# A change to a kernel

A Trainium2 kernel in raw Bass. Each change is traced through the code before it is run; then its result is given, and at the end why.

## The inputs

From the reference program:

~~~python
D_MODEL = 2048
BATCH = 1
SEQ = 256
DEPTH = 1
N_HEADS = 8
HEAD_DIM = 128
ATTN_DIM = N_HEADS * HEAD_DIM
IDX_HEADS = 16
IDX_DIM = 64
TOPK_MAX = 256
Q_BLOCK = 128
NUM_BUCKETS = 32
MAX_DISTANCE = 128
CONV_CH = 1024
CONV_WIDTH = 31
D_FF = 5632
FFN_RES_WEIGHT = 0.5
EPS = 1e-6
IN_SPLITS = (ATTN_DIM,
             ATTN_DIM,
             ATTN_DIM,
             IDX_HEADS * IDX_DIM,
             IDX_DIM,
             IDX_HEADS,
             2 * CONV_CH,
             2 * D_MODEL)
IN_DIM = int(sum(IN_SPLITS))
IN_OFFSETS = tuple(int(o) for o in np.cumsum(IN_SPLITS)[:-1])
kernel_name = "hybrid_dsa_conformer_gated_macaron"
_drawn_inputs = setup_inputs
def setup_inputs(seed: int = 0) -> dict:
    key = jax.random.key(seed)
    ks = iter(jax.random.split(key, 32))
    f32 = jnp.float32
    def w(shape, fan_in):
        return jax.random.normal(next(ks), (DEPTH,) + shape, f32) * fan_in ** -0.5
    def gain(n):
        return 1.0 + 0.05 * jax.random.normal(next(ks), (DEPTH, n), f32)
    def small(n, s=0.02):
        return s * jax.random.normal(next(ks), (DEPTH, n), f32)
    x = jax.random.normal(next(ks), (BATCH, SEQ, D_MODEL), f32)
    rel_bias = 0.5 * jax.random.normal(next(ks), (NUM_BUCKETS, N_HEADS), f32)
    return {
        "x": x,
        "rel_bias": rel_bias,
        "ffn1_pre_g": gain(D_MODEL),
        "ffn1_wg": w((D_MODEL, D_FF), D_MODEL),
        "ffn1_wu": w((D_MODEL, D_FF), D_MODEL),
        "ffn1_wd": w((D_FF, D_MODEL), D_FF),
        "ffn1_post_g": gain(D_MODEL),
        "mix_pre_g": gain(D_MODEL),
        "w_in": w((D_MODEL, IN_DIM), D_MODEL),
        "b_gate": small(2 * D_MODEL, 0.1),
        "w_o": w((ATTN_DIM, D_MODEL), ATTN_DIM),
        "conv_dw": w((CONV_WIDTH, CONV_CH), CONV_WIDTH),
        "conv_dw_b": small(CONV_CH),
        "conv_ln_g": gain(CONV_CH),
        "conv_ln_b": small(CONV_CH),
        "w_pw2": w((CONV_CH, D_MODEL), CONV_CH),
        "w_out": w((D_MODEL, D_MODEL), D_MODEL),
        "mix_post_g": gain(D_MODEL),
        "ffn2_pre_g": gain(D_MODEL),
        "ffn2_wg": w((D_MODEL, D_FF), D_MODEL),
        "ffn2_wu": w((D_MODEL, D_FF), D_MODEL),
        "ffn2_wd": w((D_FF, D_MODEL), D_FF),
        "ffn2_post_g": gain(D_MODEL),
    }
def setup_inputs(seed=0):
    import zlib
    import numpy as np
    out = dict(_drawn_inputs(seed))
    spreads = {}
    factors = {'conv_ln_b': 4.273, 'ffn2_post_g': 3.581}
    for name, (base, spread) in spreads.items():
        noise = np.random.default_rng([zlib.crc32(name.encode()), seed]).standard_normal(out[name].shape)
        drawn = base * np.exp(spread * noise) if base else spread * noise
        out[name] = __import__('jax').numpy.asarray(drawn.astype(out[name].dtype))
    for name, factor in factors.items():
        out[name] = (out[name] * factor).astype(out[name].dtype)
    return out
~~~

## The kernel

This version passes the check below. Parts that the changes do not touch are left out, as marked.

~~~python
import numpy as np
import concourse.bass as bass
from concourse import mybir
from contextlib import ExitStack
P = 128
D = 2048
SEQ = 256
TT = SEQ // P
KT = D // P
FF = 5632
FT = FF // P
CW = 512
EPS = 1e-6
HEADS, HD = 8, 128
IH, IDIM = 16, 64
# ... lines 16 to 35 left out
GLU_AT = KI_AT + IDIM + IH
GATE_AT = GLU_AT + 2 * CONV
NSMALL = IDIM + IH
# ... lines 39 to 84 left out
def build(nc, x, rel_bias, f1_wg, f1_wu, f1_wd, f1_post, w_in, b_gate, w_o, conv_dw,
# ... lines 86 to 90 left out
    with ctx:
# ... lines 92 to 157 left out
        qi_t, o_qi = sb("qi_t", [P, IH // 2, SEQ])
        ki_t, _ = sb("ki_t", [P, 2, SEQ])
# ... lines 160 to 182 left out
        relu_d, _ = sb("relu_d", [P, 2, 2 * SEQ], over=o_sg)
# ... lines 184 to 191 left out
        banks = ctx.enter_context(nc.psum_tensor("banks", [P, 8, CW], f32))
        acc = banks[:].rearrange("p (b t) n -> p b t n", t=TT)
        msc = banks[:, 4:8, :]
        blocks = msc.rearrange("p b (c t) -> p (b c) t", t=SEQ)
        def spare_blocks(group):
            return banks[:, 4 * group + M6:4 * group + M7 + 1, :].rearrange("p b (c t) -> p (b c) t", t=SEQ)
        kiwi = msc[0:NSMALL, 1, 0:SEQ]
# ... lines 199 to 241 left out
        dots_ready, relu_ready, score_added, score_masked, sel_ready, mask_ready = (
            sem("dots_ready"), sem("relu_ready"), sem("score_added"), sem("score_masked"),
# ... lines 244 to 454 left out
        def _(act):
# ... lines 456 to 691 left out
            def sigmoid_glu(i):
                buf = produced(f"gt{i}")
                if i:
                    act.wait_ge(glu_ready, 1)
                else:
                    act.wait_ge(zeros_ready, 3)
                for t in range(TT):
                    ins = nc.scalar.activation(sg[:, t, :], acc[:, buf, t, :], ACT.Sigmoid, scale=stat[:, RSTD + t:RSTD + t + 1])
                ins.then_inc(acc_free[buf], 1)
            def evict_tr(i, dst, src):
                act.wait_ge(tr_psum, i + 1)
                nc.scalar.activation(dst, src, ACT.Copy).then_inc(tr_evicted, 1)
            def half(i):
                return blocks[:, KB * (i % 2):KB * (i % 2) + KB, :]
            def sigmoid_gate(name, t_out):
                _, _, buf, freed = MIX[name]
                act.wait_ge(acc_free[buf], freed + 1)
                nc.scalar.activation(t_out, t_out, ACT.Sigmoid).then_inc(gate_ready, 1)
            def small_out(i):
                act.wait_ge(tr_psum, i + 1)
                for t in range(TT):
                    src = half(i)[:, 0, t * P:t * P + NSMALL]
                    for a in range(2):
                        nc.scalar.activation(ki_pad[:, t, a, IDIM * a:IDIM * (a + 1)], src[:, 0:IDIM], ACT.Copy,
                                             scale=stat[:, RSTD + t:RSTD + t + 1])
                    ins = nc.scalar.activation(small[:, t, :], src, ACT.Copy, scale=stat[:, RSTD + t:RSTD + t + 1])
                ins.then_inc(tr_evicted, 1)
            ffn(0)
            start_phase(1, lambda j: hi_in("a0", j))
            for t in range(TT):
                hi_in("gt0", t)
                row_squares(1, t)
            span("gt0", TT, 8)
            for j in range(4):
                hi_in("kiwi", j, 4, NSMALL)
            sigmoid_glu(0)
            span("a1", 0, 2)
            evict_tr(0, dwt[:], msc[:, 0, 0:CT * TAPS].rearrange("p (c w) -> p c w", w=TAPS))
            evict_tr(1, rel_rows[:], msc[0:HEADS, 2, 0:RELS])
            span("a1", 2, 4)
            produced("kiwi")
            nc.scalar.activation(small_t[:], kiwi, ACT.Copy).then_inc(kiwi_evicted, 1)
            span("a1", 4, 7)
            act.wait_ge(zeros_ready, 3)
            evict_tr(2, conv_in[:, 0:KB, PAD:PAD + SEQ], half(2))
            span("a1", 7, 8)
            span("gt1", 0, 1)
            small_out(3)
            span("gt1", 1, 8)
            span("qk0", 0, 1)
            evict_tr(4, ki_t[:], half(4)[:, 0:2, :])
            span("qk0", 1, 4)
            sigmoid_glu(1)
            span("qk0", 4, 8)
            span("qk1", 0, 3)
            evict_tr(5, conv_in[:, KB:2 * KB, PAD:PAD + SEQ], half(5))
            span("qk1", 3, 4)
            to_nat("qk0", 6)
            dsts = [qi_t, qi_t, q_t, q_t, k_t, k_t]
            names = [f"qk{i}" for i in range(6)] + ["v0", "v1"]
            for i in range(6):
                if i < 5:
                    span(names[i + 1], 4, 8)
                    span(names[i + 2], 0, 2)
                    evict_tr(6 + i, dsts[i][:, KB * (i % 2):KB * (i % 2) + KB, :], half(6 + i))
                    span(names[i + 2], 2, 4)
                    to_nat(names[i + 1], 7 + i)
                else:
                    span("v0", 4, 8)
                    span("v1", 0, 2)
                    evict_tr(6 + i, dsts[i][:, KB:2 * KB, :], half(6 + i))
                    span("v1", 2, 4)
            def to_v(i):
                buf = produced(f"v{i}")
                for t in range(TT):
                    ins = nc.scalar.activation(v_n[:, t, i * CW:(i + 1) * CW], acc[:, buf, t, :], ACT.Copy,
                                               scale=stat[:, RSTD + t:RSTD + t + 1])
                ins.then_inc(acc_free[buf], 1)
            def relu(u):
                n = SEQ if u % 2 == 0 else P
# ... lines 772 to 778 stand in the diff
            span("gc0", 0, 4)
            to_v(1)
            for j in range(4, 8):
                hi_in("gc0", j)
                if j >= 6:
                    relu(j - 6)
            for j in range(8):
                hi_in("gc1", j)
                relu(2 + j)
                if j == 2:
                    act.wait_ge(ln_centred, 1)
                    nc.scalar.activation(squares[:], conv_out[:], ACT.Square).then_inc(ln_squares, 1)
                if j == 6:
                    sigmoid_gate("gc0", gconv[:, 0])
            for j in range(8):
                hi_in("gc2", j)
                if j < 6:
                    relu(10 + j)
                if j == 1:
                    act.wait_ge(ln_var, 1)
                    nc.scalar.activation(ln_rstd[:], ln_rstd[:], ACT.Sqrt).then_inc(ln_std, 1)
                if j == 4:
                    act.wait_ge(ln_scaled, 1)
                if j in (4, 5):
                    for c in range(KB * (j - 4), KB * (j - 3)):
                        ins = nc.scalar.activation(conv_out[:, c, :], conv_out[:, c, :], ACT.Silu,
                                                   scale=vec[:, LNG + c:LNG + c + 1], bias=vec[:, LNB + c:LNB + c + 1])
                if j == 5:
                    ins.then_inc(convf_ready, 1)
                if j == 7:
                    act.wait_ge(convf_ready, 1)
                    nc.scalar.activation(conv_hi[:], conv_out[:], ACT.Copy).then_inc(convhi_ready, 1)
            for j in range(8):
                hi_in("gc3", j)
                if j == 1:
                    sigmoid_gate("gc1", gconv[:, 1])
                if j == 6:
                    sigmoid_gate("gc2", gconv[:, 2])
            def attend(k):
                if 0 <= k - 2 < HEADS:
                    act.wait_ge(pt_psum, k - 1)
                    if k - 2 >= 2:
                        act.wait_ge(pv_psum, k - 3)
                    nc.scalar.activation(p_t[:, k % 2, :], msc[:, 2, 0:SPAN], ACT.Copy).then_inc(pt_ready, 1)
                if 0 <= k - 3 < HEADS:
                    act.wait_ge(pv_psum, k - 2)
                    nc.scalar.activation(attn_hi[:, k - 3, :], msc[:, 3, SEQ * ((k - 3) % 2):SEQ * ((k - 3) % 2) + SEQ],
                                         ACT.Copy).then_inc(athi_ready, 1)
            def exponentials(k):
                if k < HEADS:
                    lg, s = logit[k % 2], k % 2 * 2
                    act.wait_ge(max_ready, k + 1)
                    nc.scalar.activation(lg[:, 0:SEQ], lg[:, 0:SEQ], ACT.Exp, bias=stat[:, NMX + s:NMX + s + 1],
                                         accum_out=stat[:, RSUM + s:RSUM + s + 1])
                    nc.scalar.activation(lg[:, SEQ:SPAN], lg[:, SEQ:SPAN], ACT.Exp, bias=stat[:, NMX + s + 1:NMX + s + 2],
                                         accum_out=stat[:, RSUM + s + 1:RSUM + s + 2]).then_inc(exp_ready, 1)
            for g in range(24):
                hi_in(f"pw{g // 4}" if g < 16 else "ga0", g % 4 if g < 16 else g - 16)
                if g == 5:
                    sigmoid_gate("gc3", gconv[:, 3])
                if g % 2 == 1 and g >= 3:
                    attend((g - 3) // 2)
                if g % 2 == 0 and g >= 4:
                    exponentials((g - 4) // 2)
            for i in range(BLK):
                span(f"wo{i}", 0, 4)
                nxt = f"ga{i + 1}" if i < BLK - 1 else "out0"
                span(nxt, 0, 2)
                sigmoid_gate(f"ga{i}", sg[:])
                span(nxt, 2, 8)
                act.wait_ge(mixed_psum, i + 1)
                if i == 0:
                    act.wait_ge(pv_psum, HEADS)
                nc.scalar.activation(mix_hi[:, KB * i:KB * i + KB, :], half(i), ACT.Copy).then_inc(mixhi_ready, 1)
                for k, q in enumerate(OUT_SEVEN):
                    if q // 2 == i:
                        act.wait_ge(outsum_ready, k + 1)
                        nc.scalar.activation(out_hi[:, k], out_sum[:, k], ACT.Copy).then_inc(outhi_ready, 1)
            def hi_out(j):
                n = MIX["out1"][0] + j
# ... lines 859 to 888 left out
        def _(dve):
# ... lines 890 to 1252 left out
            def add_scores(u):
                t, n, at0 = (1, SEQ, 0) if u % 2 == 0 else (0, P, SEQ)
                dve.wait_ge(relu_ready, u + 1)
                for a, dst in ((0, score), (1, work)):
                    d, h = dst[:, at0:at0 + n], u // 2 * 2 + a
                    src, w = relu_d[:, u % 2, a * n:(a + 1) * n], small[:, t, IDIM + h:IDIM + h + 1]
# ... lines 1259 to 1275 left out
            def attend(k):
# ... lines 1277 to 1283 left out
                if 0 <= k - 3 < HEADS:
                    h = k - 3
                    dve.wait_ge(athi_ready, h + 1)
                    nc.vector.tensor_tensor(attn_lo[:, h, :], msc[:, 3, SEQ * (h % 2):SEQ * (h % 2) + SEQ], attn_hi[:, h, :],
                                            ALU.subtract).then_inc(atlo_ready, 1)
                if k < HEADS:
# ... lines 1290 to 1293 left out
                    link(nc.vector.scalar_tensor_tensor(out=lg[:], in0=msc[:, k % 2, 0:SPAN], scalar=float(HD) ** -0.5,
# ... lines 1295 to 1328 left out
            link(nc.vector.tensor_scalar(small[:, :, IDIM:NSMALL], small[:, :, IDIM:NSMALL], float(IH) ** -0.5, None, ALU.mult))
# ... lines 1330 to 1340 left out
            for j in range(8):
                lo_in("gc1", j)
                if j == 1:
                    dve.wait_ge(ln_psum, 1)
                    mu = msc[:, 0:1, 0:SEQ].to_broadcast([P, CT, SEQ])
# ... lines 1346 to 1352 left out
            for j in range(8):
                lo_in("gc2", j)
                if j == 0:
                    dve.wait_ge(ln_psum, 2)
                    nc.vector.tensor_scalar(ln_rstd[:, 0, :], msc[:, 1, 0:SEQ], EPS, None, ALU.add).then_inc(ln_var, 1)
# ... lines 1358 to 1488 left out
        def _(pe):
            def mm(o, a, b, **kw):
                return nc.tensor.matmul(o, a, b, **kw)
            def slab_tile(t, j, ready, buf, hi_, lo_, first, last, kts=SK, width=CW):
# ... lines 1493 to 1495 left out
                for k in range(kts):
                    mm(o, k_tile(hi_, first + k, t), vh[:, k, :], start=first + k == 0, stop=False)
                    mm(o, k_tile(lo_, first + k, t), vh[:, k, :], start=False, stop=False)
                pe.wait_ge(lo_ready, ready)
                for k in range(kts):
                    ins = mm(o, k_tile(hi_, first + k, t), vl[:, k, :], start=False, stop=first + k == last)
                return ins
            def slab(j, ready, buf, hi_, lo_, first, last, kts=SK, width=CW, opening=False):
                vh, vl = slot_view(whi, j % RING, kts, width), slot_view(wlo, j % RING, kts, width)
                for k in range(kts):
# ... lines 1506 to 1511 left out
                    for t in range(TT):
                        mm(o[t], k_tile(hi_, kt, t), vh[:, k, :], start=kt == 0, stop=False)
                    for t in range(TT):
                        mm(o[t], k_tile(lo_, kt, t), vh[:, k, :], start=False, stop=False)
                    if k == 0:
                        pe.wait_ge(lo_ready, ready)
                    for t in range(TT):
                        ins = mm(o[t], k_tile(hi_, kt, t), vl[:, k, :], start=False, stop=kt == last)
# ... lines 1520 to 1565 left out
            def seven_products(seven, ready, g, group, opens, closes, acts, sums, low):
# ... lines 1567 to 1574 left out
                def high(o, x, w, opens=False):
                    mm(o, x[0], w[0], start=opens, stop=False)
                    mm(o, x[1], w[0], start=False, stop=False)
                def low_pass(o, x, w, closes=False):
                    return mm(o, x[0], w[1], start=False, stop=closes)
# ... lines 1580 to 1638 left out
                    else:
                        pe.wait_ge(hidden_ready, SUMMED * f + c)
                    transposed(nat[:], 0, KB, dst=spare_blocks(group)).then_inc(h_psum, 1)
                up0()
                summed_chunks(pe.Fori, summed)
                down0 = base + UP_CHUNKS * UP_SLABS
                def down_slab(n, q, buf):
                    slab(n, down0 + n + 1, buf, h_hi, h_lo, q * SK, FT - 1)
                def quad(half, n, q):
                    if q in SEVEN_OF[half]:
                        i = SEVEN_OF[half].index(q)
                        acts = [[k_tile(t, 2 * q + k, m) for t in (h_hi, h_lo)] for m, k in ((0, 0), (0, 1), (1, 1))]
                        if q in EXTRA:
                            sums = [t[:, EXTRA.index(q)] for t in (extra_hi, extra_lo)]
                            pe.wait_ge(extra_lo_ready, len(EXTRA) * f + EXTRA.index(q) + 1)
                        else:
                            sums = [t[:, i] for t in (down_hi, down_lo)]
                            pe.wait_ge(asumlo_ready, ASUMS * f + len(SEVEN) + i + 1)
                        seven_products(down_seven(f, half, i), down0 + n + 1, n % RING, 1 - half, i == 0,
                                       i == len(SEVEN_OF[half]) - 1, acts, sums, down_wsum_lo)
                    else:
                        for o in range(2):
                            if half == 0 and q == 0 and o:
                                pe.wait_ge(hf_ready, UP_CHUNKS * f + SUMMED)
                            down_slab(n + o, q, 2 * (1 - half) + o)
                for q in range(DOWN_SLABS):
                    if q % 2 == 0:
                        pe.wait_ge(hlo_ready, UP_CHUNKS * f + q // 2 + 1)
                    if q == DOWN_SEVEN[0]:
                        pe.wait_ge(hf_ready, UP_CHUNKS * (f + 1))
                    quad(0, 2 * q, q)
                    if q == 3:
                        hidden_transpose(SUMMED, 0)
                pe.wait_ge(combined, combined_count(f, SUMMED + 1, 2))
                for i, q in enumerate(FRONT):
                    if i == 2:
                        pe.wait_ge(combined, combined_count(f, SUMMED + 1, 5))
                    quad(1, HALF_SLABS + 2 * i, q)
                for k, q in enumerate(REST):
                    down_slab(REST2 + k, q, 0)
                for k, q in enumerate(REST[:-RING]):
                    down_slab(REST3 + k, q, 1)
                def args_of(j):
                    n = REST3 + len(REST) - RING + j
                    return n, down0 + n + 1, 1, h_hi, h_lo, REST[j - RING] * SK, FT - 1
                last_slabs(p + 1, args_of)
            def slabs(name, a, b, hi_=act_hi, lo_=act_lo, kts=SK, width=CW):
                n0, count, buf, freed = MIX[name]
                if a == 0:
                    pe.wait_ge(acc_free[buf], freed)
                def args_of(j):
                    return j, n0 + j + 1, buf, hi_, lo_, j * kts, count * kts - 1, kts, width
                ahead = RING if name == f"out{BLK - 1}" else 0
                for j in range(a, b - ahead):
                    slab(*args_of(j))
                if ahead:
                    pe.wait_ge(combined, OUT_COMBINED + 5)
                    last_slabs(2, lambda j: args_of(count - RING + j))
            def tr(i, emit):
                if i >= 2:
                    pe.wait_ge(tr_evicted, i - 1)
                emit(KB * (i % 2)).then_inc(tr_psum, 1)
            def tr_nat(i):
                tr(i, lambda b0: transposed(nat[:], b0, KB))
            def tr_dw(b0):
                for c in range(CT):
                    ins = nc.tensor.transpose(msc[:, 0, c * TAPS:(c + 1) * TAPS], dw_rows[:, c * P:(c + 1) * P], ident[0:TAPS, 0:TAPS])
                return ins
            def tr_rel(b0):
                return mm(msc[0:HEADS, 2, 0:RELS], relb[:], onehot[:, 0:RELS], start=True, stop=True)
            def tr_small(b0):
                for t in range(TT):
                    ins = nc.tensor.transpose(blocks[:, b0, t * P:t * P + NSMALL], small_t[:, t * P:(t + 1) * P],
                                              ident[0:NSMALL, 0:NSMALL])
                return ins
            def tr_ki(b0):
                pe.wait_ge(tr_evicted, 4)
                for a in range(2):
                    for t in range(TT):
                        ins = nc.tensor.transpose(blocks[:, b0 + a, t * P:(t + 1) * P], ki_pad[:, t, a, :], ident[:])
                return ins
            def dots(u):
# ... lines 1721 to 1728 stand in the diff
            def attend(k):
                if k < HEADS:
                    if k >= 2:
                        pe.wait_ge(max_ready, k - 1)
                    o = msc[:, k % 2, :]
                    mm(o[:, 0:SEQ], q_t[:, k, P:SEQ], k_t[:, k, :], start=True, stop=True)
                    mm(o[:, SEQ:SPAN], q_t[:, k, 0:P], k_t[:, k, 0:P], start=True, stop=True).then_inc(logit_psum, 1)
                if 0 <= k - 2 < HEADS:
                    h, lg = k - 2, logit[k % 2]
                    pe.wait_ge(prob_ready, h + 1)
                    if h:
                        pe.wait_ge(pt_ready, h)
                    nc.tensor.transpose(msc[:, 2, 0:P], lg[:, SEQ:SPAN], ident[:])
                    nc.tensor.transpose(msc[:, 2, P:SEQ], lg[:, 0:P], ident[:])
                    nc.tensor.transpose(msc[:, 2, SEQ:SPAN], lg[:, P:SEQ], ident[:]).then_inc(pt_psum, 1)
                if 0 <= k - 3 < HEADS:
                    h = k - 3
                    pe.wait_ge(pt_ready, h + 1)
                    if h:
                        pe.wait_ge(atlo_ready, h)
                    o = msc[:, 3, SEQ * (h % 2):SEQ * (h % 2) + SEQ]
                    mm(o, v_n[:, 0, h * HD:(h + 1) * HD], p_t[:, h % 2, 0:SEQ], start=True, stop=False)
                    mm(o[:, P:SEQ], v_n[:, 1, h * HD:(h + 1) * HD], p_t[:, h % 2, SEQ:SPAN], start=False,
                       stop=True).then_inc(pv_psum, 1)
            pe.wait_ge(consts_ready, 1)
            for _ in range(WARM):
                mm(msc[:, 3, 0:P], ident[:], ident[:], start=True, stop=True)
            ffn(0)
            pe.wait_ge(acc_free[0], MIX["a0"][3])
            start_phase(1, lambda j: (j, MIX["a0"][0] + j + 1, 0, act_hi, act_lo, j * SK, KT - 1))
            slabs("gt0", 0, 5)
            pe.wait_ge(mixrows_full, 48)
            tr(0, tr_dw)
            tr(1, tr_rel)
            slabs("gt0", 5, 8)
            n0 = MIX["kiwi"][0]
            for j in range(4):
                pe.wait_ge(lo_ready, n0 + j + 1)
                vh, vl = slot_view(whi, j, 4, NSMALL), slot_view(wlo, j, 4, NSMALL)
                for k in range(4):
                    kt, o = 4 * j + k, kiwi.rearrange("m (t n) -> m t n", n=P)
                    th, tl = act_hi[:, kt // 2, :, kt % 2, :], act_lo[:, kt // 2, :, kt % 2, :]
                    mm(o, vh[:, k, :], th, start=kt == 0, stop=False)
                    mm(o, vh[:, k, :], tl, start=False, stop=False)
                    ins = mm(o, vl[:, k, :], th, start=False, stop=kt == KT - 1)
                ins.then_inc(mm_done, 1)
            slabs("a1", 0, 3)
            pe.wait_ge(glu_ready, 1)
            pe.wait_ge(kiwi_evicted, 1)
            tr_nat(2)
            slabs("a1", 3, 5)
            tr(3, tr_small)
            slabs("a1", 5, 8)
            slabs("gt1", 0, 5)
            tr(4, tr_ki)
            slabs("gt1", 5, 8)
            slabs("qk0", 0, 7)
            pe.wait_ge(glu_ready, 2)
            tr_nat(5)
            slabs("qk0", 7, 8)
            names = [f"qk{i}" for i in range(6)] + ["v0", "v1"]
            for i in range(6):
                slabs(names[i + 1], 0, 5)
                pe.wait_ge(acc_free[MIX[names[i]][2]], MIX[names[i]][3] + 1)
                tr_nat(6 + i)
                slabs(names[i + 1], 5, 8)
            slabs("v1", 0, 8)
            for j in range(8):
                slabs("gc0", j, j + 1)
                if j == 5:
                    channel_mean(0)
                if j >= 2:
                    dots(j - 2)
            for j in range(8):
                slabs("gc1", j, j + 1)
                dots(6 + j)
                if j == 4:
                    channel_mean(1)
            slabs("gc2", 0, 1)
            dots(14)
# ... lines 1809 to 1888 left out
~~~

## The check

Each version is built for the chip and then run in the instruction-level simulator with its race detector on. The run must end, and the outputs must be finite and agree with the reference within bounds. A version can fail by a data race, a semaphore race, a deadlock, NaN or inf, wrong values, a read of memory that it has not written, or a refusal by the build. The simulator fills memory that was never written with NaN and refuses most reads of bytes that still belong to an earlier tile. The race detector takes semaphore waits and drains, with what follows from them, as order. Queue order serves between TensorE's matmuls and transposes, except in the row-tile case below; on another engine it does not order a compute instruction's write after an earlier compute instruction's read, whatever the distance. It also counts as data races, when nothing orders them, two engines on one PSUM bank and 32-partition quadrant, reads included; two matmuls from different row tiles of one tiling mode into one bank and quadrant; and two Pool instructions in which different Q7 cores both read or both write the same 16 partitions, the cores being counted from each operand's start partition. A wait on an engine's compute instruction covers its earlier compute instructions. Most reads of SBUF or PSUM bytes last written under another tensor's name are refused, padding included.

## Change 1, to the kernel above

~~~diff
--- before.py
+++ after.py
@@ -772,7 +772,8 @@
                 act.wait_ge(dots_ready, u + 1)
                 if u >= 2:
                     act.wait_ge(score_added, 2 * (u - 1))
-                nc.scalar.activation(relu_d[:, u % 2, 0:2 * n], msc[:, 2 + u % 2, 0:2 * n], ACT.Relu,
+                at0 = u % 2 * SEQ
+                nc.scalar.activation(relu_d[:, u % 2, 0:2 * n].rearrange("p (a n) -> p a n", n=n), msc[:, 2:4, at0:at0 + n], ACT.Relu,
                                      scale=float(IDIM) ** -0.5).then_inc(relu_ready, 1)
             to_v(0)
             span("v1", 4, 8)
@@ -1721,8 +1722,12 @@
                 t, n = (1, SEQ) if u % 2 == 0 else (0, P)
                 if u >= 2:
                     pe.wait_ge(relu_ready, u - 1)
-                mm(msc[:, 2 + u % 2, 0:2 * n], qi_t[:, u // 2, t * P:(t + 1) * P], ki_t[:, :, 0:n],
-                   start=True, stop=True).then_inc(dots_ready, 1)
+                at0 = u % 2 * SEQ
+                for a in range(2):
+                    r = slice(IDIM * a, IDIM * (a + 1))
+                    ins = mm(msc[:, 2 + a, at0:at0 + n], qi_t[r, u // 2, t * P:(t + 1) * P], ki_t[r, a, 0:n],
+                             start=True, stop=True, tile_position=(IDIM * a, 0))
+                ins.then_inc(dots_ready, 1)
             def channel_mean(bank):
                 pe.wait_ge(chan_summed, bank + 1)
                 mm(msc[:, bank, 0:SEQ], mean_w[:], chan[:, bank, :], start=True, stop=True).then_inc(ln_psum, 1)
~~~

### Trace

1. Hunks in order.
 - Hunk 1, ACT `relu(u)`: the source moves from one bank, `msc[:, 2 + u % 2, 0:2 * n]`, to two, `msc[:, 2:4, at0:at0 + n]`, with `at0 = u % 2 * SEQ`. The destination keeps the same bytes of `relu_d`, viewed as `p a n`. Waits and `relu_ready` are unchanged.
 - Hunk 2, PE `dots(u)`: one K=128 matmul becomes two K=64 matmuls at row tiles 0 and 64. Head `a` goes to `msc[:, 2 + a, at0:at0 + n]`. One `dots_ready` increment sits on the last.

2. Are the operands legal and the values the same? For a=1, `qi_t[64:128, ...]` and `ki_t[64:128, 1, 0:n]` both start at partition 64, matching `tile_position=(64, 0)`. `small_out` fills `ki_pad[:, t, a, IDIM * a:IDIM * (a + 1)]`, so after `tr_ki` the keys of copy a lie on partitions 64a to 64a+63. The old product took the other head's rows through the other half of `ki_t`; the new one leaves them out. That gives the same dot product if those halves are zero, as the name suggests; their clearing is not printed. Output of n=256 at column 256 ends at 512, inside the bank.

3. Does the ReLU view agree in shape? Even u: n=256, source [128,2,256], destination 512 columns split as 2x256. Odd u: n=128, source columns 256 to 383 of both banks, destination 256 columns split as 2x128. `add_scores` reads `a * n:(a + 1) * n`, which matches. ScalarE may read PSUM, and the skill's advanced details page says one instruction can read several banks.

4. Do the two row tiles of one `dots` meet in a bank? a=0 always writes msc bank 2 (physical 6), and a=1 always bank 3 (physical 7). Successive u keep that assignment, so no two row tiles of this mode share a bank. The semaphore on the a=1 matmul covers the a=0 one, since matmuls complete in program order.

5. First use of bank 3 by `dots(0)`: its previous contents come from `tr_nat(11)`, evicted by `evict_tr(11, ...)`, which reads `half(11)`, banks 2 and 3 together. `dots(0)` follows slab 2 of gc0, whose weights ACT produces after that eviction. The earlier arrangement already needed this for bank 2, and the same eviction covers bank 3.

6. Now the reuse distance. The waits are `if u >= 2: pe.wait_ge(relu_ready, u - 1)` in `dots`, and `act.wait_ge(dots_ready, u + 1)` in `relu`. Formerly u=0 used bank 2 and u=1 bank 3, so adjacent units never shared a bank. After the change:
 - u=0: writes banks 2 and 3, columns 0 to 255.
 - u=1: writes banks 2 and 3, columns 256 to 383, with no relu wait.
 - u=2: waits `relu_ready` >= 1, so `relu(0)` is done; `relu(1)` may still be reading columns 256 to 383 of both banks.
 - u=8: waits for 7, so `relu(6)` is done; `relu(7)` is open.
 - u=15: waits for 14, so `relu(13)` is done; `relu(14)` is open.
 The bytes are disjoint, but the banks and all four quadrants are the same. The PSUM page says a TensorE write against a ScalarE read collides at disjoint columns too.

7. Does some other chain order `dots(u)` against `relu(u-1)`? Numbering slabs s from gc0, PE issues `dots(s-2)` after slab s, and ACT issues `relu(s-6)` after `hi_in` s.
 - Relu first: `dots(s-5)` follows slab s-3, needing only `hi_in` up to s-3, so nothing holds it behind `relu(s-6)`.
 - Dots first: the ring could do it if `hi_in` s waits for slab s-RING, which covers `dots(s-RING-3)`. Reaching `dots(s-5)` would need RING at most 2. The `hi_in` body and RING are left out, but the kiwi loop uses `slot_view(whi, j, 4, NSMALL)` for j=0..3 without a modulo, which points to four slots. With four, only `dots(s-7)` is covered.
 - `act.wait_ge(score_added, 2 * (u - 1))` orders `relu(u)` behind the scores of u-2, not behind `dots(u+1)`.
 No printed line closes either direction.

8. Remaining places: `relu_d` reuse is unchanged, and `channel_mean` uses msc banks 0 and 1, untouched. No wait cycle is added, since every wait keeps its count and each unit still posts one increment.

9. Ranking: the arithmetic and the row tiling hold, and no deadlock is visible. The bank swap removed the separation on which the two-deep handshake relied. The forecast is a PSUM bank conflict between PE's `dots(u)` and ACT's `relu(u-1)`, reported as a data race, possibly as early as `dots(1)` against `relu(0)`. The residual doubt is the unprinted ring depth.

Verdict before the run: it fails with a data race (chance of passing: 7 in 100).

### Result

The version failed with a data race.

~~~text
PsumBankConflict: PSUM bank conflict (core 0): Activation READ(banks) and the earlier PE WRITE(banks) both use PSUM bank 6, partitions 0-31, and nothing orders them: the earlier instruction is PE instruction #4469 and engine Activation is only synchronized with PE instructions through #4456.
Prior Instruction I-12703 :  PE Matmult out=[dt.float32@banks_set+3328:[[4096, 128], [1, 128]]] in=[dt.float32@ki_t_94_set:[[512, 64], [1, 128]], dt.float32@qi_t_93_set:[[2048, 64], [1, 128]]] start_tensor_calc=True stop_tensor_calc=True tile_size=(64, 128) tile_position=(0, 0) 
Current Instruction I-3247 : ACT Activation wait:S[dots_ready]>=1 out=[dt.float32@relu_d_116_set:[[1024, 128], [1, 512]]] in=[dt.float32@banks_set+3072:[[4096, 128], [512, 2], [1, 256]], 0, 0.125, 0] func=ActivationFunctionType.Relu  update:S[relu_ready]++1
~~~

## Trying a fix

Steps 6, 7 and 9: `+3328` is column 256 of physical bank 6, so PE #4469 is `dots(1)`, head 0; `relu(0)` reads `+3072`, ordered only through #4456. `dots(u)` must wait for `relu(u-1)`, since banks 0 and 1 serve `channel_mean` and every unit fills both others.

~~~diff
--- before.py
+++ after.py
@@ -1721,6 +1721,6 @@
             def dots(u):
                 t, n = (1, SEQ) if u % 2 == 0 else (0, P)
-                if u >= 2:
-                    pe.wait_ge(relu_ready, u - 1)
+                if u >= 1:
+                    pe.wait_ge(relu_ready, u)
                 at0 = u % 2 * SEQ
                 for a in range(2):
~~~

`relu(u)` waits for `dots(u)`, and `dots(u+1)` now for `relu(u)`, so both directions are closed on both banks. The new risk is a wait cycle: `dots(u)` follows slab u+2, while `relu(u-1)` follows `hi_in` of slab u+5. A ring of three or more slots likely lets ACT get there, and its `score_added` count lies further back. `channel_mean(1)` precedes the `ln_var` wait in both orders. Left-out lines leave some doubt. Chance of passing: 88 in 100.

The patched version passed the check.

The run confirms that waiting for `relu(u-1)` clears the reported conflict and brings no deadlock in the simulator; the patched version was not run on a chip. That the ring has the "three or more slots" of the forecast was a guess at left-out lines, and the pass does not show its exact depth. The patch cures the fault and keeps the two row tiles. It gives up the overlap of `dots(u)` with `relu(u-1)`, and leaves the column split by `at0` without a use.

## Why change 1 failed

The deciding rule, stated by the check and by the Trainium skill's PSUM page, is that two engines conflict by bank and 32-partition quadrant, not by address, so a split by columns separates nothing.

Before the change, `msc[:, 2 + u % 2, 0:2 * n]` put adjacent units in different banks, and the wait for `relu(u-2)` sufficed.

A chip is exposed too: that page reports `PSUM_COLLISION` for a TensorE write against a ScalarE read, disjoint columns included, when the two overlap in time (not run).

The trace in hindsight. Steps 6 and 7 decided it: step 6 found that `relu(u-1)` stays open while `dots(u)` writes the same banks, and step 7 sought another ordering. The pair named last, "`dots(1)` against `relu(0)`", is the message's pair. Recounted, step 2 ends with an output "of n=256 at column 256", which no unit has. An even u has n=256 at column 0, and an odd u has n=128 at column 256, ending at 384, as steps 3 and 6 say. The output stays inside the bank all the same, so the verdict does not rest on it.

The numbers of steps 6 and 7 hold: waits 1, 7 and 14 at u=2, 8 and 15; a ring of at most 2 would be needed, and four covers only `dots(s-7)`.

Step 7 rested on the unprinted `hi_in` body and a guess of four slots. The result settles that nothing there orders this pair. Step 2 left the zeroing of `ki_pad` open; the patched version keeps the K=64 products and agrees with the reference within the check's bounds, which bears out the values.

To carry over. When a change replaces alternating PSUM banks by column halves of shared banks, recheck each handshake two units deep: a TensorE write must be ordered, by a wait or by what follows from one, against every access of another engine to that bank and quadrant, even where columns differ.
